# The 31-tap depthwise convolution: its multiplies and adds redistributed over ScalarE, GpSimd and VectorE, with the buffers and semaphores that support the new split

A Trainium2 kernel in raw Bass, reviewed for correctness before it was run.

## The reference

~~~python
import math
import jax, jax.numpy as jnp
from jax import lax
import numpy as np
D_MODEL = 1024
BATCH = 1
SEQ = 256
DEPTH = 2
CHUNK = 64
WINDOW = 128
N_HEADS = 16
N_KV_HEADS = 4
HEAD_DIM = 64
GQA_GROUP = N_HEADS // N_KV_HEADS
ATTN_WIDTH = N_HEADS * HEAD_DIM
KV_WIDTH = N_KV_HEADS * HEAD_DIM
CONV_CH = 1024
CONV_WIDTH = 31
SC_CH = 1024
SC_WIDTH = 3
N_BRANCH = 3
FFN_HIDDEN = int(math.ceil(8 * D_MODEL / 3 / 256)) * 256
PLE_DIM = 256
N_BUCKETS = 32
MAX_DISTANCE = 128
EPS = 1e-6
NEG_INF = -1e30
IN_SPLITS = [ATTN_WIDTH, KV_WIDTH, KV_WIDTH, 2 * CONV_CH, SC_CH, SC_CH, SC_CH, N_BRANCH * D_MODEL]
IN_COLS = sum(IN_SPLITS)
kernel_name = "hybrid_gated_swa_conformer_shortconv_trunk"
def rmsnorm(x, g):
    x32 = x.astype(jnp.float32)
    y = x32 * lax.rsqrt(jnp.mean(x32 * x32, axis=-1, keepdims=True) + EPS)
    return (y * g.astype(jnp.float32)).astype(x.dtype)
def layernorm(x, g, b):
    x32 = x.astype(jnp.float32)
    mu = jnp.mean(x32, axis=-1, keepdims=True)
    var = jnp.mean(jnp.square(x32 - mu), axis=-1, keepdims=True)
    y = (x32 - mu) * lax.rsqrt(var + EPS)
    return (y * g.astype(jnp.float32) + b.astype(jnp.float32)).astype(x.dtype)
def t5_bucket(rel):
    half = N_BUCKETS // 2
    exact = half // 2
    ret = jnp.where(rel > 0, half, 0)
    n = jnp.abs(rel)
    large = exact + (jnp.log(jnp.maximum(n, 1).astype(jnp.float32) / exact)
                     / math.log(MAX_DISTANCE / exact) * (half - exact)).astype(jnp.int32)
    large = jnp.minimum(large, half - 1)
    return ret + jnp.where(n < exact, n, large)
def band_rel_bias(table):
    i = jnp.arange(CHUNK)[:, None]
    j = jnp.arange(2 * CHUNK)[None, :]
    rel = j - CHUNK - i
    bias = table[t5_bucket(rel)]
    bias = jnp.transpose(bias, (2, 0, 1)).astype(jnp.float32)
    return bias.reshape(N_KV_HEADS, GQA_GROUP, CHUNK, 2 * CHUNK)
def window_attention(q, k, v, sinks, bias):
    b, s, _ = q.shape
    nc = s // CHUNK
    q = q.reshape(b, nc, CHUNK, N_KV_HEADS, GQA_GROUP, HEAD_DIM)
    k = k.reshape(b, nc, CHUNK, N_KV_HEADS, HEAD_DIM)
    v = v.reshape(b, nc, CHUNK, N_KV_HEADS, HEAD_DIM)
    def band(t):
        prev = jnp.pad(t, ((0, 0), (1, 0), (0, 0), (0, 0), (0, 0)))[:, :-1]
        return jnp.concatenate([prev, t], axis=2)
    kb, vb = band(k), band(v)
    logits = jnp.einsum('bnigrd,bnjgd->bngrij', q, kb).astype(jnp.float32) * (HEAD_DIM ** -0.5)
    logits = logits + bias
    valid = (jnp.arange(nc)[:, None] > 0) | (jnp.arange(2 * CHUNK)[None, :] >= CHUNK)
    logits = jnp.where(valid[None, :, None, None, None, :], logits, NEG_INF)
    sink_col = jnp.broadcast_to(
        sinks.astype(jnp.float32).reshape(N_KV_HEADS, GQA_GROUP)[None, None, :, :, None, None],
        logits.shape[:-1] + (1,))
    probs = jax.nn.softmax(jnp.concatenate([logits, sink_col], axis=-1), axis=-1)[..., :-1]
    out = jnp.einsum('bngrij,bnjgd->bnigrd', probs.astype(vb.dtype), vb)
    return out.reshape(b, s, ATTN_WIDTH)
def causal_dwconv(x, w):
    kw, c = w.shape
    return lax.conv_general_dilated(
        x, w[:, None, :].astype(x.dtype), window_strides=(1,), padding=[(kw - 1, 0)],
        dimension_numbers=('NWC', 'WIO', 'NWC'), feature_group_count=c)
def setup_inputs(seed: int = 0) -> dict:
    key = jax.random.key(seed)
    ks = jax.random.split(key, 24)
    f32 = jnp.float32
    def nrm(k, shape, scale):
        return jax.random.normal(k, shape, f32) * scale
    def gain(k, shape):
        return 1.0 + 0.05 * jax.random.normal(k, shape, f32)
    L = DEPTH
    return {
        "x": jax.random.normal(ks[0], (BATCH, SEQ, D_MODEL), f32),
        "p": jax.random.normal(ks[1], (L, BATCH, SEQ, PLE_DIM), f32),
        "rel_table": nrm(ks[2], (N_BUCKETS, N_HEADS), 0.5),
        "norm_mix": gain(ks[3], (L, D_MODEL)),
        "w_in": nrm(ks[4], (L, D_MODEL, IN_COLS), D_MODEL ** -0.5),
        "attn_sinks": nrm(ks[5], (L, N_HEADS), 0.5),
        "w_attn_out": nrm(ks[6], (L, ATTN_WIDTH, D_MODEL), ATTN_WIDTH ** -0.5),
        "conv_dw": nrm(ks[7], (L, CONV_WIDTH, CONV_CH), CONV_WIDTH ** -0.5),
        "conv_dw_bias": nrm(ks[8], (L, CONV_CH), 0.02),
        "conv_ln_gain": gain(ks[9], (L, CONV_CH)),
        "conv_ln_bias": nrm(ks[10], (L, CONV_CH), 0.02),
        "w_conv_out": nrm(ks[11], (L, CONV_CH, D_MODEL), CONV_CH ** -0.5),
        "sc_conv": nrm(ks[12], (L, SC_WIDTH, SC_CH), SC_WIDTH ** -0.5),
        "w_sc_out": nrm(ks[13], (L, SC_CH, D_MODEL), SC_CH ** -0.5),
        "w_mix_out": nrm(ks[14], (L, D_MODEL, D_MODEL), D_MODEL ** -0.5),
        "norm_ffn": gain(ks[15], (L, D_MODEL)),
        "w_ffn_gate": nrm(ks[16], (L, D_MODEL, FFN_HIDDEN), D_MODEL ** -0.5),
        "w_ffn_up": nrm(ks[17], (L, D_MODEL, FFN_HIDDEN), D_MODEL ** -0.5),
        "w_ffn_down": nrm(ks[18], (L, FFN_HIDDEN, D_MODEL), FFN_HIDDEN ** -0.5),
        "w_ple": nrm(ks[19], (L, PLE_DIM, D_MODEL), PLE_DIM ** -0.5),
        "norm_ple": gain(ks[20], (L, D_MODEL)),
        "w_ple_gate": nrm(ks[21], (L, D_MODEL, D_MODEL), D_MODEL ** -0.5),
        "norm_final": gain(ks[22], (D_MODEL,)),
    }
def reference(x, p, rel_table, norm_mix, w_in, attn_sinks, w_attn_out, conv_dw, conv_dw_bias,
              conv_ln_gain, conv_ln_bias, w_conv_out, sc_conv, w_sc_out, w_mix_out, norm_ffn,
              w_ffn_gate, w_ffn_up, w_ffn_down, w_ple, norm_ple, w_ple_gate, norm_final):
    b, s, d = x.shape
    bias = band_rel_bias(rel_table)
    offs = np.cumsum(IN_SPLITS)[:-1].tolist()
    for i in range(DEPTH):
        h = rmsnorm(x, norm_mix[i])
        proj = h @ w_in[i]
        q, k, v, cglu, sc_b, sc_c, sc_h, gates = jnp.split(proj, offs, axis=-1)
        y_a = window_attention(q, k, v, attn_sinks[i], bias) @ w_attn_out[i]
        ca, cb = jnp.split(cglu, 2, axis=-1)
        c = ca * jax.nn.sigmoid(cb)
        c = causal_dwconv(c, conv_dw[i]) + conv_dw_bias[i]
        c = jax.nn.silu(layernorm(c, conv_ln_gain[i], conv_ln_bias[i]))
        y_b = c @ w_conv_out[i]
        y_c = (sc_b * causal_dwconv(sc_c * sc_h, sc_conv[i])) @ w_sc_out[i]
        g = jax.nn.sigmoid(gates.reshape(b, s, N_BRANCH, d))
        mix = g[:, :, 0] * y_a + g[:, :, 1] * y_b + g[:, :, 2] * y_c
        x = x + mix @ w_mix_out[i]
        h2 = rmsnorm(x, norm_ffn[i])
        x = x + (jax.nn.silu(h2 @ w_ffn_gate[i]) * (h2 @ w_ffn_up[i])) @ w_ffn_down[i]
        gate = jax.nn.sigmoid(rmsnorm(x, norm_ple[i]) @ w_ple_gate[i])
        x = x + (p[i] @ w_ple[i]) * gate
    return rmsnorm(x, norm_final)
_drawn_inputs = setup_inputs
def setup_inputs(seed=0):
    import zlib
    import numpy as np
    out = dict(_drawn_inputs(seed))
    spreads = {}
    factors = {'attn_sinks': 8.0, 'conv_dw_bias': 3.298, 'conv_ln_bias': 7.046, 'norm_ple': 5.539}
    for name, (base, spread) in spreads.items():
        noise = np.random.default_rng([zlib.crc32(name.encode()), seed]).standard_normal(out[name].shape)
        drawn = base * np.exp(spread * noise) if base else spread * noise
        out[name] = __import__('jax').numpy.asarray(drawn.astype(out[name].dtype))
    for name, factor in factors.items():
        out[name] = (out[name] * factor).astype(out[name].dtype)
    return out
~~~

## The kernel before

This version passed the check below.

Parts that the change does not touch are left out, as marked.

~~~python
from contextlib import ExitStack
import numpy as np
import concourse.bass as bass
from concourse import mybir
F32 = mybir.dt.float32
F32R = mybir.dt.float32r
ACT = mybir.ActivationFunctionType
ALU = mybir.AluOpType
AX_X = mybir.AxisListType.X
P = 128
D_MODEL = 1024
SEQ = 256
DEPTH = 2
CHUNK = 64
N_HEADS = 16
N_KV_HEADS = 4
HEAD_DIM = 64
CONV_WIDTH = 31
SC_WIDTH = 3
FFN_HIDDEN = 2816
PLE_DIM = 256
N_BUCKETS = 32
MAX_DISTANCE = 128
EPS = 1e-6
NEG_INF = -1e30
DT = D_MODEL // P
FT = FFN_HIDDEN // P
PT = PLE_DIM // P
QT = N_HEADS * HEAD_DIM // P
KT = N_KV_HEADS * HEAD_DIM // P
TB = SEQ // P
CPAD = CONV_WIDTH - 1
SPAD = SC_WIDTH - 1
BPC = 16
RING = 4
RAW_RING = 2
BANKS = 4
FA = 12
FB = FT - FA
SECTIONS = [("cglu", 2 * DT, DT), ("qkv", 2 * KT + QT, DT), ("sc", 3 * DT, DT), ("attn_out", 2 * DT, DT),
# ... lines 41 to 49 left out
STRIPS, CHUNKS = _s, _b // BPC
assert CHUNKS % RING == 0 and STRIPS % BANKS == 0
USES = STRIPS // BANKS
G_MIX, G_FFN, G_PLE, CONV_B, LN_G, LN_B = (DT * i for i in range(6))
SC_W = 6 * DT
CONV_W = SC_W + SC_WIDTH * DT
NPRM = CONV_W + CONV_WIDTH * DT
REL = 2 * SEQ // 2 + CHUNK
KEYS = P + CHUNK
POOL_CONV = (0, 3, 6)
EARLY_CONV = (1, 2, 4)
LATE_CONV = (5, 7)
POOL_STEP = 3
POOL_STEPS = len(POOL_CONV) * (2 * CONV_WIDTH - 1)
CGLU_TAPS, QKV_TAPS, ATTN_TAPS, SC_TAPS = 7, 8, 6, 7
def _tap_order():
    order, done = [], [0] * DT
    for chunk in range(DT + (2 * KT + QT) // 2):
        for _ in range(CGLU_TAPS if chunk < DT else QKV_TAPS):
            left = [t for t in EARLY_CONV if t <= chunk and done[t] < CONV_WIDTH]
            if left:
                t = min(left, key=lambda u: done[u] if u != (order[-1][0] if order else None) else done[u] + .5)
                order.append((t, done[t]))
                done[t] += 1
# ... lines 74 to 77 left out
CGLU_DONE, DVE_TAPS = _tap_order()
EARLY_TAPS = CONV_WIDTH * len(EARLY_CONV)
MEAN_AT, VAR_AT = 3, 6
AMID = 3
PLE_AHEAD = 3
def build(nc, x, p, wstream, prm, gfin, sink_rows, table, onehot, ident, out):
    ctx = ExitStack()
    with ctx:
        def sb(name, shape, dt=F32):
            return ctx.enter_context(nc.sbuf_tensor(name, shape, dt))
        def sem(name):
            return ctx.enter_context(nc.semaphore(name))
        psum = [ctx.enter_context(nc.psum_tensor(f"bank{i}", [P, 512], F32)) for i in range(8)]
# ... lines 91 to 98 left out
        hf = sb("hf", [P, 4, SEQ])
        sq = sb("sq", [P, 2, SEQ])
        sqsum = sb("sqsum", [P, SEQ])
        rstd = sb("rstd", [P, SEQ])
        gated = sb("gated", [P, 2, SEQ])
        prod = sb("prod", [P, 2, SEQ])
        part = hf[:, 2:4, :]
        ple_gates = [gated[:, 0, :], gated[:, 1, :], prod[:, 0, :], prod[:, 1, :]]
        cv = sb("cv", [P, DT, CPAD + SEQ])
        pacc = sb("pacc", [P, 2, SEQ])
        ptmp = sb("ptmp", [P, 3, SEQ])
        cacc = {1: psum[5][:, 0:SEQ], 2: psum[5][:, SEQ:2 * SEQ], 4: psum[7][:, 0:SEQ],
                5: psum[5][:, 0:SEQ], 7: psum[5][:, SEQ:2 * SEQ]}
        mu = sb("mu", [P, SEQ])
        sq_last = [mu[:, :], sq[:, 1, :]]
        z = sb("z", [P, 2, SPAD + SEQ])
        zacc = sb("zacc", [P, 2, SEQ])
        qm = sb("qm", [P, DT, SEQ])
        kk = sb("kk", [P, KT, SEQ])
        vv = part
        v_tok = sb("v_tok", [P, TB, KT * P])
        bias = sb("bias", [P, N_HEADS, KEYS])
        probs = sb("probs", [P, 2, 2, P + SEQ])
        probs_t = sb("probs_t", [P, 2, P + SEQ])
        o_tok = sb("o_tok", [P, TB, P])
        smx = sb("smx", [P, 2, TB, 2])
        snm = sb("snm", [P, 2, TB, 2])
        ssk = sb("ssk", [P, 2, TB, 2])
        ssum = sb("ssum", [P, 2, TB, 2])
        sden = sb("sden", [P, 2, TB, 2])
        srec = sb("srec", [P, 2, TB, 2])
        p_in = zacc
        prms = sb("prms", [P, DEPTH, NPRM])
        pool_w = sb("pool_w", [P, len(POOL_CONV), CONV_WIDTH])
        pool_b = sb("pool_b", [P, len(POOL_CONV)])
        gfs = sb("gfs", [P, DT])
        sinks = sb("sinks", [P, DEPTH, QT * 2 * TB])
        tab = sb("tab", [N_BUCKETS, N_HEADS])
        hot = ptmp[0:N_BUCKETS, :, :].rearrange("p a b -> p (a b)")[:, 0:REL]
        rel_bias = pacc[0:N_HEADS, :, :].rearrange("p a b -> p (a b)")[:, 0:REL]
        idt = sb("idt", [P, P])
        eps = sb("eps", [P, 1])
        unused = sb("unused", [P, 1])
        ones = sb("ones", [P, P])
        rel_dram = nc.dram_tensor("rel_bias_by_distance", (N_HEADS, REL), F32, kind="Internal").ap()
        rel_rows = nc.dram_tensor("rel_bias_rows", (N_HEADS, P, REL), F32, kind="Internal").ap()
        x_in = [sem("x_in0"), sem("x_in1")]
        p_loaded = sem("p_loaded")
        prm_in = sem("prm_in")
        idt_in = sem("idt_in")
        tab_in = sem("tab_in")
        sinks_in = sem("sinks_in")
        consts_set = sem("consts_set")
        dve_set = sem("dve_set")
        pool_prm = sem("pool_prm")
        rel_made = sem("rel_made")
        rel_copied = sem("rel_copied")
        rel_stored = sem("rel_stored")
        bias_in = sem("bias_in")
        bias_ready = sem("bias_ready")
        raw_loaded = [sem(f"raw_loaded{i}") for i in range(RAW_RING)]
        half_ready = sem("half_ready")
        hi_ready = sem("hi_ready")
        lo_ready = sem("lo_ready")
# ... lines 163 to 186 left out
        pv_done = sem("pv_done")
        o_ready = sem("o_ready")
        ot_done = sem("ot_done")
        attn_hi = sem("attn_hi")
        attn_lo = sem("attn_lo")
        zacc_step = sem("zacc_step")
        sc_hi = sem("sc_hi")
        sc_lo = sem("sc_lo")
        conv_step = sem("conv_step")
        pool_step = sem("pool_step")
        cmean_done = sem("cmean_done")
        mu_ready = sem("mu_ready")
        dev_ready = sem("dev_ready")
        csq_ready = sem("csq_ready")
        csum_step = sem("csum_step")
        cvar_done = sem("cvar_done")
        cstd_ready = sem("cstd_ready")
        crstd_ready = sem("crstd_ready")
        cz_ready = sem("cz_ready")
# ... lines 206 to 228 left out
        def _(sp):
            for k in range(2):
                sp.dma_start(xs[:, k * DT // 2:(k + 1) * DT // 2, :], x[:, k * DT // 2:(k + 1) * DT // 2, :]).then_inc(x_in[k], 16)
            for n in range(RAW_RING):
                sp.dma_start(w_raw[:, n, :], wstream[n]).then_inc(raw_loaded[n], 16)
            sp.dma_start(prms[:, :, :], prm).then_inc(prm_in, 16)
            with sp.Fori(1, DEPTH * CHUNKS // RAW_RING) as i:
                for j in range(RAW_RING):
# ... lines 237 to 243 left out
        def _(pe):
# ... lines 245 to 264 left out
            def strip_quad(L, s, blk, n):
                for k in range(DT):
                    for part in range(2):
                        pe.wait_ge(hlo_ready if part else hhi_ready, (L * 3 + n) * DT + k + 1)
                        for e in range(4):
                            if k == part == 0:
# ... lines 271 to 292 left out
            pe.wait_ge(tab_in, 32)
            nc.tensor.matmul(psum[5][0:N_HEADS, 0:REL], tab[:, :], hot, start=True, stop=True).then_inc(rel_made, 1)
            pe.wait_ge(consts_set, 1)
            pe.wait_ge(idt_in, 16)
            with pe.Fori(0, DEPTH) as L:
# ... lines 298 to 371 left out
                def tiles_ready(sm, base):
                    return lambda k: pe.wait_ge(sm, base + k + 1)
                with pe.Fori(0, 2) as i:
                    branch("attn_out", i, (act_hi, act_lo, 0), tiles_ready(attn_lo, L * QT))
                sc_src = (act_hi, act_lo, DT)
                branch("sc_out", 0, sc_src, tiles_ready(sc_lo, L * DT), js=range(MEAN_AT))
                pe.wait_ge(csum_step, L * 2 * (DT - 1) + DT - 1)
                nc.tensor.matmul(psum[4][:, 0:SEQ], ones[:, :], sqsum[:, :], start=True, stop=True).then_inc(cmean_done, 1)
                branch("sc_out", 0, sc_src, None, js=range(MEAN_AT, VAR_AT))
                pe.wait_ge(csum_step, L * 2 * (DT - 1) + 2 * (DT - 1))
                nc.tensor.matmul(psum[4][:, 0:SEQ], ones[:, :], sqsum[:, :], start=True, stop=True).then_inc(cvar_done, 1)
                branch("sc_out", 0, sc_src, None, js=range(VAR_AT, DT))
                with pe.Fori(0, 2) as i:
# ... lines 385 to 417 left out
        def _(act):
            act.dma_start(tab[:, :], table).then_inc(tab_in, 16)
            act.dma_start(hot, onehot).then_inc(tab_in, 16)
            act.dma_start(idt[:, :], ident).then_inc(idt_in, 16)
            act.dma_start(sinks[:, :, :], sink_rows).then_inc(sinks_in, 16)
            act.dma_start(gfs[:, :], gfin).then_inc(sinks_in, 16)
            def copy(o, i, **kw):
                return nc.scalar.activation(o, i, ACT.Identity, **kw)
            def round_chunk(L, n, after=None, dc=0, dn=0):
# ... lines 427 to 429 left out
                if after is not None:
                    act.wait_ge(strip_done, L * STRIPS + after)
                copy(w_hi[:, n % RING, :], w_raw[:, n % RAW_RING, :]).then_inc(hi_ready, 1)
            def load_root_table():
                nc.scalar.activation(unused[:, :], eps[:, :], ACT.Sqrt)
# ... lines 435 to 439 left out
            def root(q):
                act.wait_ge(ms_ready, q + 1)
                nc.scalar.activation(rstd[:, :], psum[4][:, 0:SEQ], ACT.Sqrt, bias=eps[:, :]).then_inc(std_ready, 1)
            def round_h(q):
                for t in range(DT):
                    act.wait_ge(hf_ready, q * DT + t + 1)
                    copy(h_hi[:, t, :], hf[:, t % 4, :]).then_inc(hhi_ready, 1)
            act.wait_ge(consts_set, 2)
            load_root_table()
# ... lines 449 to 453 left out
            for k in range(2):
                half = slice(k * BPC * P // 2, (k + 1) * BPC * P // 2)
                copy(w_hi[:, 0, half], w_raw[:, 0, half]).then_inc(hi_ready if k else half_ready, 1)
            root(0)
            round_chunk(0, 1)
            act.wait_ge(prm_in, 16)
            round_h(0)
            act.wait_ge(rel_made, 1)
            copy(rel_bias, psum[5][0:N_HEADS, 0:REL]).then_inc(rel_copied, 1)
            for n in range(RAW_RING, RING):
                round_chunk(0, n)
            with act.Fori(0, DEPTH) as L:
# ... lines 466 to 470 left out
                        round_chunk(L, c + RING, AFTER[c])
                    else:
                        round_chunk(L, c + RING, 2 * RING * i + AFTER[c], dn=(RING // RAW_RING) * i)
                def activate(u, s, func, partner, ds=0):
                    bank = s % BANKS
                    act.wait_ge(strip_done, L * STRIPS + 4 * ds + s + 1)
                    if partner is not None:
                        act.wait_ge(bank_read[partner % BANKS], L * USES + ds + partner // BANKS + 2)
                    nc.scalar.activation(gated[:, u % 2, :], psum[bank][:, 0:SEQ], func).then_inc(bank_read[bank], 1)
                with act.If(L > 0):
                    root(L * 3)
                    round_h(L * 3)
                    for n in range(RING // 2, RING):
                        round_chunk(L, n)
                for t in range(DT):
                    activate(t, 2 * t, ACT.Sigmoid, 2 * (t - 2) + 1 if t >= 2 else None)
                    if t > 0:
                        after_chunk(t - 1)
                for s in range(2 * KT + QT):
                    g = S0["qkv"] + s
                    wait_strip(act, L, g)
                    dst = kk[:, s, :] if s < KT else vv[:, s - KT, :] if s < 2 * KT else qm[:, s - 2 * KT, :]
                    copy(dst, psum[g % BANKS][:, 0:SEQ], scale=1.0 if s < 2 * KT else HEAD_DIM ** -0.5
                         ).then_inc(bank_read[g % BANKS], 1)
                    if s % 2:
                        after_chunk(C0["qkv"] + s // 2 - 1)
                act.wait_ge(vt_done, L + 1)
                copy(v_tok[:, :, :], psum[6][:, 0:TB * KT * P].rearrange("p (b f) -> p b f", b=TB)).then_inc(vtok_ready, 1)
                def exponentials(t):
                    r = t % 2
                    act.wait_ge(sm_ready, L * QT + t + 1)
                    nc.scalar.activation(sden[:, r, :, :], ssk[:, r, :, :], ACT.Exp)
                    for e in range(2):
                        for b in range(TB):
                            cols = slice(0, P) if b == 0 else slice(P + CHUNK, P + SEQ)
                            last = nc.scalar.activation(probs[:, r, e, cols], probs[:, r, e, cols], ACT.Exp,
                                                        bias=snm[:, r, b, e:e + 1], accum_out=ssum[:, r, b, e:e + 1])
                        last.then_inc(exp_done, 1)
                def copy_probs(t):
                    for e in range(2):
                        act.wait_ge(pt_done, L * 2 * QT + 2 * t + e + 1)
                        if t > 0:
                            act.wait_ge(pv_done, L * QT + t)
                        copy(probs_t[:, e, :], psum[6 + e][:, 0:P + SEQ]).then_inc(pt_copied, 1)
                def round_attn(t):
                    act.wait_ge(ot_done, L * QT + t + 1)
                    copy(act_hi[:, t, :], psum[7][:, 0:SEQ]).then_inc(attn_hi, 1)
                def round_sc(t):
                    g = S0["sc"] + 3 * t + 2
                    wait_read(act, L, g, g % BANKS)
                    copy(act_hi[:, DT + t, :], prod[:, t % 2, :]).then_inc(sc_hi, 1)
                for j in range(C0["attn_out"] - C0["sc"]):
                    after_chunk(C0["sc"] + j - 1)
                    if 0 <= j - 3 < QT:
                        round_attn(j - 3)
                    if 0 <= j - 1 < QT:
                        copy_probs(j - 1)
                    for s in (2 * j, 2 * j + 1):
                        t, kind = s // 3, s % 3
                        if kind == 0:
                            activate(DT + t, S0["sc"] + s, ACT.Identity, S0["sc"] + s - 5 if t >= 2 else 2 * (DT - 2 + t) + 1)
                        if kind == 1 and t >= 1:
                            round_sc(t - 1)
                    if j < QT:
                        exponentials(j)
                round_sc(DT - 1)
                def branch_gates(name, u0, j, partner, chunk=True):
                    activate(u0 + j, S0[name] + 2 * j, ACT.Sigmoid, partner)
                    if chunk:
                        after_chunk(C0[name] + j - 1)
                def dev_squares(t):
                    act.wait_ge(dev_ready, L * DT + t + 1)
                    if t >= 2:
                        act.wait_ge(csum_step, L * 2 * (DT - 1) + DT - 1 + max(1, t - 2))
                    nc.scalar.activation(sq[:, t % 2, :], cv[:, t, CPAD:], ACT.Square).then_inc(csq_ready, 1)
                def conv_silu(t):
                    act.wait_ge(cz_ready, L * DT + t + 1)
                    act.nop(nofuse=True)
                    nc.scalar.activation(cv[:, t, CPAD:], cv[:, t, CPAD:], ACT.Silu,
                                         scale=prms[:, L, LN_G + t:LN_G + t + 1],
                                         bias=prms[:, L, LN_B + t:LN_B + t + 1]).then_inc(csilu_ready, 1)
                def round_conv(t):
                    act.wait_ge(csilu_ready, L * DT + t + 1)
                    copy(act_hi[:, t, :], cv[:, t, CPAD:]).then_inc(conv_hi, 1)
                for j in range(DT):
                    branch_gates("attn_out", 2 * DT, j,
                                 S0["attn_out"] + 2 * (j - 2) + 1 if j >= 2 else S0["sc"] + 3 * (DT - 2 + j) + 1)
                for j in range(DT):
                    branch_gates("sc_out", 3 * DT, j, S0["sc_out"] + 2 * (j - 2) + 1, chunk=j < VAR_AT - 1 or j > VAR_AT)
                    if j == VAR_AT - 1:
                        load_root_table()
                        after_chunk(C0["sc_out"] + j - 1)
                    if j == MEAN_AT - 1:
                        act.wait_ge(cmean_done, L + 1)
                        copy(mu[:, :], psum[4][:, 0:SEQ]).then_inc(mu_ready, 1)
                    if MEAN_AT <= j < VAR_AT:
                        for t in range(DT):
                            if t * (VAR_AT - 1 - MEAN_AT) // DT == j - MEAN_AT:
                                dev_squares(t)
                    if j == VAR_AT - 1:
                        act.wait_ge(cvar_done, L + 1)
                        nc.scalar.activation(rstd[:, :], psum[4][:, 0:SEQ], ACT.Sqrt, bias=eps[:, :]).then_inc(cstd_ready, 1)
                        after_chunk(C0["sc_out"] + VAR_AT - 1)
                        for t in range(DT):
# ... lines 575 to 578 left out
                for j in range(DT):
                    branch_gates("conv_out", 4 * DT, j, S0["conv_out"] + 2 * (j - 2) + 1)
                    act.wait_ge(mix_ready, L * DT + j + 1)
                    copy(act_hi[:, DT + j, :], qm[:, j, :]).then_inc(mix_hi, 1)
                def strip_added(name):
                    return lambda t: wait_read(act, L, S0[name] + t, (S0[name] + t) % BANKS)
                for c in range(-1, DT // 2 - 1):
                    after_chunk(C0["mix_out"] + c)
# ... lines 587 to 589 left out
                after_chunk(C0["mix_out"] + DT // 2 - 1)
                def ffn_unit(name, f0, j, i=0, chunk=True):
                    ds = i * 2
                    s = S0[name] + 2 * j
# ... lines 594 to 598 left out
                    act.nop(nofuse=True)
                    copy(act_hi[:, j + i * RING, :], prod[:, j % 2, :]).then_inc(ffn_hi, 1)
                for j in range(RING):
                    ffn_unit("ffn_a", 0, j, chunk=j > 0)
# ... lines 603 to 612 left out
                act.wait_ge(p_loaded, (L + 1) * 16)
                copy(act_hi[:, FA:FA + PT, :], p_in[:, :, :]).then_inc(p_hi, 1)
                for c in range(-1, DT * FB // BPC - 1):
                    after_chunk(C0["down_b"] + c)
                square_last(strip_added("down_b"))
                for t in range(DT):
                    s = S0["ple"] + t
                    wait_strip(act, L, s)
                    copy(qm[:, t, :], psum[s % BANKS][:, 0:SEQ]).then_inc(bank_read[s % BANKS], 1)
                    if t == PLE_AHEAD - 1:
                        root(L * 3 + 2)
# ... lines 624 to 638 left out
        def _(dve):
# ... lines 640 to 661 left out
            def normalise_tiles(q, L, col):
# ... lines 663 to 665 left out
                for t in range(DT):
# ... lines 667 to 670 left out
                    nc.vector.scalar_tensor_tensor(out=hf[:, t % 4, :], in0=xs[:, t, :], in1=rstd[:, :],
                                                   scalar=prms[:, L, col + t:col + t + 1],
                                                   op0=ALU.mult, op1=ALU.mult).then_inc(hf_ready, 1)
                split(DT - 2)
                split(DT - 1)
            dve.wait_ge(sq0_ready, 1)
            nc.vector.tensor_tensor(qm[:, 0:2, :], qm[:, 0:2, :], qm[:, 2:4, :], ALU.add).then_inc(sq0_added, 1)
            dve.wait_ge(sq0_added, 1)
            nc.vector.tensor_tensor(sqsum[:, :], qm[:, 0, :], qm[:, 1, :], ALU.add).then_inc(sqsum_ready, 1)
            dve.wait_ge(sq0_ready, 2)
            for e in range(2):
                nc.vector.tensor_tensor(sq_last[e], qm[:, 4 + e, :], qm[:, 6 + e, :], ALU.add).then_inc(sq_ready, 1)
            dve.wait_ge(half_ready, 1)
            half = slice(0, BPC * P // 2)
# ... lines 685 to 690 left out
            low_chunk(0, 1)
            dve.wait_ge(prm_in, 16)
            normalise_tiles(0, 0, G_MIX)
            for n in range(2, RING):
                low_chunk(0, n)
            dve.wait_ge(sinks_in, 32)
            dve.wait_ge(dve_set, 1)
            with dve.Fori(0, DEPTH) as L:
                with dve.If(L > 0):
                    norm(L * 3, L, G_MIX)
                    for n in range(RING // 2, RING):
                        low_chunk(L, n)
                for b, t in enumerate(POOL_CONV):
                    nc.vector.tensor_copy(pool_w[:, b, :], prms[:, L, CONV_W + t * CONV_WIDTH:CONV_W + (t + 1) * CONV_WIDTH])
                nc.vector.tensor_copy(pool_b[:, :], prms[:, L, CONV_B:CONV_B + POOL_CONV[-1] + 1:POOL_STEP]
                                      ).then_inc(pool_prm, 1)
                def after_chunk(c, i=0):
                    if c + RING >= CHUNKS:
                        with dve.If(L < DEPTH - 1):
                            low_chunk(L, c + RING, AFTER[c])
                    elif isinstance(i, int):
                        low_chunk(L, c + RING, AFTER[c])
                    else:
                        low_chunk(L, c + RING, 2 * RING * i + AFTER[c], dn=RING * i)
                def gate_product(o, u, s, ds=0):
                    dve.wait_ge(strip_done, L * STRIPS + 4 * ds + s + 1)
                    dve.wait_ge(bank_read[(s - 1) % BANKS], L * USES + ds + (s - 1) // BANKS + 2)
                    nc.vector.tensor_tensor(o, psum[s % BANKS][:, 0:SEQ], gated[:, u % 2, :],
                                            ALU.mult).then_inc(bank_read[s % BANKS], 1)
                at = [0]
                def tap_count(t, k):
                    return L * len(DVE_TAPS) + DVE_TAPS.index((t, k)) + 1
                def taps(upto):
                    for a in range(at[0], upto):
                        t, k = DVE_TAPS[a]
# ... lines 726 to 746 left out
                def softmax(t):
# ... lines 748 to 763 left out
                    flat = [a[:, r, :, :].rearrange("p b e -> p (b e)") for a in (smx, snm, ssk)]
                    nc.vector.tensor_tensor(flat[0], flat[0], ns, ALU.max).then_inc(snm_ready, 1)
                    dve.wait_ge(snm_ready, (L * QT + t) * 2 + 1)
                    nc.vector.tensor_scalar(flat[1], flat[0], -1.0, None, ALU.mult).then_inc(snm_ready, 1)
                    nc.vector.tensor_tensor(flat[2], ns, flat[0], ALU.subtract).then_inc(sm_ready, 1)
                def denominators(t):
                    r = t % 2
                    dve.wait_ge(exp_done, L * 2 * QT + 2 * t + 2)
                    nc.vector.tensor_tensor(srec[:, r, :, :], sden[:, r, :, :], ssum[:, r, :, :], ALU.add).then_inc(den_ready, 1)
                    dve.wait_ge(den_ready, L * QT + t + 1)
                    nc.vector.reciprocal(smx[:, r, :, :], srec[:, r, :, :]).then_inc(rec_ready, 1)
                def normalise(t):
# ... lines 776 to 781 left out
                    nc.vector.tensor_tensor(o_tok[:, :, :].rearrange("p b (e d) -> p (b e) d", e=2),
                                            psum[6][:, 0:2 * P].rearrange("p (c d) -> p c d", d=HEAD_DIM), rec,
                                            ALU.mult).then_inc(o_ready, 1)
                def low_attn(t):
                    dve.wait_ge(attn_hi, L * QT + t + 1)
# ... lines 787 to 789 left out
                def short_conv(t, k):
                    w = prms[:, L, SC_W + t * SC_WIDTH + k:SC_W + t * SC_WIDTH + k + 1]
                    src = z[:, t % 2, k:k + SEQ]
                    if k == 0:
                        s = S0["sc"] + 3 * t + 1
                        wait_read(dve, L, s, s % BANKS)
                        if t >= 2:
                            wait_read(dve, L, s - 5, (s - 5) % BANKS)
                        nc.vector.tensor_scalar(zacc[:, t % 2, :], src, w, None, ALU.mult).then_inc(zacc_step, 1)
                    else:
                        dve.wait_ge(zacc_step, zstep(t, k - 1))
                        nc.vector.scalar_tensor_tensor(out=zacc[:, t % 2, :], in0=src, scalar=w, in1=zacc[:, t % 2, :],
                                                       op0=ALU.mult, op1=ALU.add).then_inc(zacc_step, 1)
                def low_sc(t):
                    dve.wait_ge(sc_hi, L * DT + t + 1)
                    low(act_lo[:, DT + t, :], prod[:, t % 2, :], act_hi[:, DT + t, :], sc_lo)
                for j in range(C0["attn_out"] - C0["sc"]):
# ... lines 807 to 817 left out
                    for s in (2 * j, 2 * j + 1):
# ... lines 819 to 825 left out
                        if kind == 2:
                            g = S0["sc"] + s
                            wait_strip(dve, L, g)
                            dve.wait_ge(zacc_step, zstep(t, SC_WIDTH - 1))
                            if t >= 2:
                                dve.wait_ge(sc_lo, L * DT + t - 1)
                            nc.vector.tensor_tensor(prod[:, t % 2, :], psum[g % BANKS][:, 0:SEQ], zacc[:, t % 2, :],
                                                    ALU.mult).then_inc(bank_read[g % BANKS], 1)
                low_sc(DT - 1)
                for j in range(DT):
                    gate_product(qm[:, j, :], 2 * DT + j, S0["attn_out"] + 2 * j + 1)
                    after_chunk(C0["attn_out"] + j - 1)
                    taps(EARLY_TAPS + ATTN_TAPS * (j + 1))
                for j in range(DT):
                    gate_product(part[:, j % 2, :], 3 * DT + j, S0["sc_out"] + 2 * j + 1)
                    wait_read(dve, L, S0["sc_out"] + 2 * j + 1, (S0["sc_out"] + 2 * j + 1) % BANKS)
                    nc.vector.tensor_tensor(qm[:, j, :], qm[:, j, :], part[:, j % 2, :], ALU.add).then_inc(mix_added, 1)
                    if j < VAR_AT - 1 or j > VAR_AT:
                        after_chunk(C0["sc_out"] + j - 1)
                    if j < MEAN_AT - 1:
                        taps(EARLY_TAPS + ATTN_TAPS * DT + SC_TAPS * (j + 1) if j < MEAN_AT - 2 else len(DVE_TAPS))
                    if j == MEAN_AT - 1:
                        dve.wait_ge(mu_ready, L + 1)
                        for t in range(DT):
                            nc.vector.tensor_tensor(cv[:, t, CPAD:], cv[:, t, CPAD:], mu[:, :], ALU.subtract).then_inc(dev_ready, 1)
                    if j == VAR_AT - 1:
                        dve.wait_ge(cstd_ready, L + 1)
                        nc.vector.reciprocal(rstd[:, :], rstd[:, :]).then_inc(crstd_ready, 1)
                        dve.wait_ge(crstd_ready, L + 1)
                        for t in range(DT):
                            nc.vector.tensor_tensor(cv[:, t, CPAD:], cv[:, t, CPAD:], rstd[:, :], ALU.mult).then_inc(cz_ready, 1)
                        after_chunk(C0["sc_out"] + VAR_AT - 2)
                        after_chunk(C0["sc_out"] + VAR_AT - 1)
# ... lines 859 to 862 left out
                for j in range(DT):
# ... lines 864 to 866 left out
                    wait_read(dve, L, s, s % BANKS)
                    nc.vector.tensor_tensor(qm[:, j, :], qm[:, j, :], part[:, j % 2, :], ALU.add).then_inc(mix_ready, 1)
                    dve.wait_ge(mix_hi, L * DT + j + 1)
                    low(act_lo[:, DT + j, :], qm[:, j, :], act_hi[:, DT + j, :], mix_lo)
                    after_chunk(C0["conv_out"] + j - 1)
                def add_strip(name, t):
                    s = S0[name] + t
                    wait_strip(dve, L, s)
                    nc.vector.tensor_tensor(xs[:, t, :], psum[s % BANKS][:, 0:SEQ], xs[:, t, :],
                                            ALU.add).then_inc(bank_read[s % BANKS], 1)
                after_chunk(C0["mix_out"] - 1)
                for t in range(DT):
# ... lines 879 to 883 left out
                after_chunk(C0["mix_out"] + DT // 2 - 1)
                def ffn_unit(name, f0, j, i=0, chunk=True):
                    ds = i * 2
                    s = S0[name] + 2 * j
# ... lines 888 to 922 left out
                for t in range(DT):
                    s = S0["ple_gate"] + t
                    wait_read(dve, L, s, s % BANKS)
                    nc.vector.tensor_tensor(qm[:, t, :], qm[:, t, :], ple_gates[t % 4], ALU.mult).then_inc(ple_prod, 1)
                    if t % 2 or t == DT - 2:
                        for u in (t - 1, t) if t < DT - 2 else (t,):
                            dve.wait_ge(ple_prod, L * DT + u + 1)
                            nc.vector.tensor_tensor(xs[:, u, :], xs[:, u, :], qm[:, u, :], ALU.add).then_inc(ple_added, 1)
                    if t in (3, DT - 1):
                        after_chunk(C0["ple_gate"] + (t > 3))
            inverse(3 * DEPTH)
            for t in range(DT):
                nc.vector.scalar_tensor_tensor(out=xs[:, t, :], in0=xs[:, t, :], scalar=gfs[:, t:t + 1], in1=rstd[:, :],
                                               op0=ALU.mult, op1=ALU.mult).then_inc(out_ready, 1)
        @block.gpsimd
        def _(pool):
            def sum_squares(q, ready):
                base = (q - 1) * (2 * DT - 6)
                for t in range(DT - 2):
                    ready(t)
                    if t > 0:
                        pool.wait_ge(sqsum_step, base + 2 * t - 1)
                    o = sq[:, 0, :] if t else sqsum[:, :]
                    nc.gpsimd.tensor_tensor(o, xs[:, t, :], xs[:, t, :], ALU.mult).then_inc(sqsum_step, 1)
                    if t > 0:
                        pool.wait_ge(sqsum_step, base + 2 * t)
                        nc.gpsimd.tensor_tensor(sqsum[:, :], sqsum[:, :], sq[:, 0, :], ALU.add
                                                ).then_inc(sqsum_step if t < DT - 3 else sqsum_ready, 1)
            pool.wait_ge(rel_copied, 1)
            pool.dma_start(rel_dram, rel_bias).then_inc(rel_stored, 16)
            pool.wait_ge(rel_stored, 16)
            pool.dma_start(rel_rows, bass.AP(tensor=rel_dram.tensor, offset=0, ap=[[REL, N_HEADS], [0, P], [1, REL]])
                           ).then_inc(rel_stored, 16)
            pool.wait_ge(rel_stored, 32)
            skewed = bass.AP(tensor=rel_rows.tensor, offset=P - 1, ap=[[REL - 1, P], [P * REL, N_HEADS], [1, KEYS]])
            pool.dma_start(bias[:, :, :], skewed).then_inc(bias_in, 16)
            pool.wait_ge(bias_in, 16)
            nc.gpsimd.memset(bias[0:CHUNK, :, P:KEYS], NEG_INF).then_inc(bias_ready, 1)
            pool.wait_ge(bias_ready, 1)
            nc.gpsimd.memset(bias[CHUNK:P, :, 0:CHUNK], NEG_INF).then_inc(bias_ready, 1)
            pool.wait_ge(bias_ready, 2)
            pool.wait_ge(dve_set, 1)
            pool.wait_ge(prm_in, 16)
            with pool.Fori(0, DEPTH) as L:
                pool.wait_ge(pool_prm, L + 1)
                for b, t in enumerate(POOL_CONV):
                    base = L * POOL_STEPS + b * (2 * CONV_WIDTH - 1)
                    if b:
                        pool.wait_ge(pool_step, base)
                    wait_read(pool, L, 2 * t + 1, (2 * t + 1) % BANKS)
                    pool.nop(nofuse=True)
                    nc.gpsimd.tensor_scalar(pacc[:, 0, :], cv[:, t, 0:SEQ], pool_w[:, b, 0:1], pool_b[:, b:b + 1],
                                            ALU.mult, ALU.add).then_inc(pool_step, 1)
                    for k in range(1, CONV_WIDTH + 1):
                        if k < CONV_WIDTH:
                            nc.gpsimd.tensor_scalar(ptmp[:, k % 3, :], cv[:, t, k:k + SEQ], pool_w[:, b, k:k + 1], 0.0,
                                                    ALU.mult, ALU.add).then_inc(pool_step, 1)
                        if k > 1:
                            pool.wait_ge(pool_step, base + 2 * k - 2)
                            o = pacc[:, 0, :] if k < CONV_WIDTH else cv[:, t, CPAD:]
                            nc.gpsimd.tensor_tensor(o, pacc[:, 0, :], ptmp[:, (k - 1) % 3, :], ALU.add).then_inc(pool_step, 1)
                pool.wait_ge(pool_step, (L + 1) * POOL_STEPS)
                for n, t in enumerate(POOL_CONV[1:] + EARLY_CONV + LATE_CONV):
                    if t == EARLY_CONV[0]:
                        pool.wait_ge(conv_step, L * len(DVE_TAPS) + EARLY_TAPS)
                    if t == LATE_CONV[0]:
                        pool.wait_ge(conv_step, (L + 1) * len(DVE_TAPS))
                    if n:
                        pool.wait_ge(csum_step, L * 2 * (DT - 1) + n)
                    a = sqsum[:, :] if n else cv[:, POOL_CONV[0], CPAD:]
                    nc.gpsimd.tensor_tensor(sqsum[:, :], a, cv[:, t, CPAD:], ALU.add).then_inc(csum_step, 1)
                for t in range(DT):
                    if t >= 1:
# ... lines 996 to 998 left out
                        a = sq[:, 0, :] if t == 1 else sqsum[:, :]
                        nc.gpsimd.tensor_tensor(sqsum[:, :], a, sq[:, t % 2, :], ALU.add).then_inc(csum_step, 1)
                s = S0["sc"] + 3 * DT - 1
                wait_read(pool, L, s, s % BANKS)
                pool.nop(nofuse=True)
                pool.dma_start(p_in[:, :, :], p[:, L, :, :]).then_inc(p_loaded, 16)
                def strip_added(name):
                    return lambda t: wait_read(pool, L, S0[name] + t, (S0[name] + t) % BANKS)
                sum_squares(L * 3 + 1, strip_added("mix_out"))
                sum_squares(L * 3 + 2, strip_added("down_b"))
# ... lines 1009 to 1065 left out
def kernel(**inputs):
# ... lines 1067 to 1085 left out
    for name in arrays:
        arrays[name] = np.ascontiguousarray(arrays[name])
        args.append(nc.dram_tensor(f"in_{name}", arrays[name].shape, mybir.dt.from_np(arrays[name].dtype),
                                   kind="ExternalInput").ap())
    args.append(nc.dram_tensor("out_y", (P, DT, SEQ), F32, kind="ExternalOutput").ap())
# ... lines 1091 to 1095 left out
~~~

## The change

GpSimd used to do both the tap products and the running sum for three channel tiles, and VectorE did the other five tiles. The change has ScalarE form each tap product as an Identity activation with a per-partition weight, with the bias folded into tap 0. The products go through the four-slot ring `cprod`, and GpSimd only adds. GpSimd can then carry five tiles (0, 3, 4, 5, 6) and VectorE keeps 1, 2 and 7. ScalarE's products are spread over the cglu, qkv, sc and attn_out sections so they fill its idle time.

~~~diff
--- before.py
+++ after.py
@@ -55,14 +55,17 @@
 CONV_W = SC_W + SC_WIDTH * DT
 NPRM = CONV_W + CONV_WIDTH * DT
 REL = 2 * SEQ // 2 + CHUNK
 KEYS = P + CHUNK
-POOL_CONV = (0, 3, 6)
-EARLY_CONV = (1, 2, 4)
-LATE_CONV = (5, 7)
-POOL_STEP = 3
-POOL_STEPS = len(POOL_CONV) * (2 * CONV_WIDTH - 1)
-CGLU_TAPS, QKV_TAPS, ATTN_TAPS, SC_TAPS = 7, 8, 6, 7
+POOL_CONV = (0, 3, 4, 5, 6)
+EARLY_CONV = (1, 2)
+LATE_CONV = (7,)
+POOL_ADDS = CONV_WIDTH - 1
+POOL_STEPS = len(POOL_CONV) * POOL_ADDS
+PRODUCTS = len(POOL_CONV) * CONV_WIDTH
+PROD_RING = 4
+CGLU_TAPS, QKV_TAPS, ATTN_TAPS = 5, 5, 4
+CGLU_PRODUCTS, QKV_PRODUCTS, SC_PRODUCTS = 4, 4, 6
 def _tap_order():
     order, done = [], [0] * DT
     for chunk in range(DT + (2 * KT + QT) // 2):
         for _ in range(CGLU_TAPS if chunk < DT else QKV_TAPS):
@@ -104,12 +107,11 @@
         prod = sb("prod", [P, 2, SEQ])
         part = hf[:, 2:4, :]
         ple_gates = [gated[:, 0, :], gated[:, 1, :], prod[:, 0, :], prod[:, 1, :]]
         cv = sb("cv", [P, DT, CPAD + SEQ])
-        pacc = sb("pacc", [P, 2, SEQ])
-        ptmp = sb("ptmp", [P, 3, SEQ])
-        cacc = {1: psum[5][:, 0:SEQ], 2: psum[5][:, SEQ:2 * SEQ], 4: psum[7][:, 0:SEQ],
-                5: psum[5][:, 0:SEQ], 7: psum[5][:, SEQ:2 * SEQ]}
+        pacc = sb("pacc", [P, SEQ])
+        cprod = sb("cprod", [P, PROD_RING, SEQ])
+        cacc = {1: psum[5][:, 0:SEQ], 2: psum[5][:, SEQ:2 * SEQ], 7: psum[5][:, 0:SEQ]}
         mu = sb("mu", [P, SEQ])
         sq_last = [mu[:, :], sq[:, 1, :]]
         z = sb("z", [P, 2, SPAD + SEQ])
         zacc = sb("zacc", [P, 2, SEQ])
@@ -128,15 +130,13 @@
         sden = sb("sden", [P, 2, TB, 2])
         srec = sb("srec", [P, 2, TB, 2])
         p_in = zacc
         prms = sb("prms", [P, DEPTH, NPRM])
-        pool_w = sb("pool_w", [P, len(POOL_CONV), CONV_WIDTH])
-        pool_b = sb("pool_b", [P, len(POOL_CONV)])
         gfs = sb("gfs", [P, DT])
         sinks = sb("sinks", [P, DEPTH, QT * 2 * TB])
         tab = sb("tab", [N_BUCKETS, N_HEADS])
-        hot = ptmp[0:N_BUCKETS, :, :].rearrange("p a b -> p (a b)")[:, 0:REL]
-        rel_bias = pacc[0:N_HEADS, :, :].rearrange("p a b -> p (a b)")[:, 0:REL]
+        hot = cprod[0:N_BUCKETS, 0:2, :].rearrange("p a b -> p (a b)")[:, 0:REL]
+        rel_bias = cprod[0:N_HEADS, 2:4, :].rearrange("p a b -> p (a b)")[:, 0:REL]
         idt = sb("idt", [P, P])
         eps = sb("eps", [P, 1])
         unused = sb("unused", [P, 1])
         ones = sb("ones", [P, P])
@@ -149,9 +149,8 @@
         tab_in = sem("tab_in")
         sinks_in = sem("sinks_in")
         consts_set = sem("consts_set")
         dve_set = sem("dve_set")
-        pool_prm = sem("pool_prm")
         rel_made = sem("rel_made")
         rel_copied = sem("rel_copied")
         rel_stored = sem("rel_stored")
         bias_in = sem("bias_in")
@@ -192,8 +191,9 @@
         zacc_step = sem("zacc_step")
         sc_hi = sem("sc_hi")
         sc_lo = sem("sc_lo")
         conv_step = sem("conv_step")
+        prod_ready = sem("prod_ready")
         pool_step = sem("pool_step")
         cmean_done = sem("cmean_done")
         mu_ready = sem("mu_ready")
         dev_ready = sem("dev_ready")
@@ -476,8 +476,25 @@
                     act.wait_ge(strip_done, L * STRIPS + 4 * ds + s + 1)
                     if partner is not None:
                         act.wait_ge(bank_read[partner % BANKS], L * USES + ds + partner // BANKS + 2)
                     nc.scalar.activation(gated[:, u % 2, :], psum[bank][:, 0:SEQ], func).then_inc(bank_read[bank], 1)
+                made = [0]
+                def added(n):
+                    b, k = divmod(n, CONV_WIDTH)
+                    return L * POOL_STEPS + b * POOL_ADDS + max(k, 1)
+                def conv_products(upto):
+                    for n in range(made[0], min(upto, PRODUCTS)):
+                        b, k = divmod(n, CONV_WIDTH)
+                        t = POOL_CONV[b]
+                        if k == 0:
+                            wait_read(act, L, 2 * t + 1, (2 * t + 1) % BANKS)
+                        if n >= PROD_RING:
+                            act.wait_ge(pool_step, added(n - PROD_RING))
+                        act.nop(nofuse=True)
+                        w = CONV_W + t * CONV_WIDTH + k
+                        copy(cprod[:, n % PROD_RING, :], cv[:, t, k:k + SEQ], scale=prms[:, L, w:w + 1],
+                             **(dict(bias=prms[:, L, CONV_B + t:CONV_B + t + 1]) if k == 0 else {})).then_inc(prod_ready, 1)
+                        made[0] = n + 1
                 with act.If(L > 0):
                     root(L * 3)
                     round_h(L * 3)
                     for n in range(RING // 2, RING):
@@ -485,16 +502,19 @@
                 for t in range(DT):
                     activate(t, 2 * t, ACT.Sigmoid, 2 * (t - 2) + 1 if t >= 2 else None)
                     if t > 0:
                         after_chunk(t - 1)
+                        conv_products(CGLU_PRODUCTS * t)
+                before_qkv, before_sc = CGLU_PRODUCTS * (DT - 1), CGLU_PRODUCTS * (DT - 1) + QKV_PRODUCTS * (KT + QT // 2)
                 for s in range(2 * KT + QT):
                     g = S0["qkv"] + s
                     wait_strip(act, L, g)
                     dst = kk[:, s, :] if s < KT else vv[:, s - KT, :] if s < 2 * KT else qm[:, s - 2 * KT, :]
                     copy(dst, psum[g % BANKS][:, 0:SEQ], scale=1.0 if s < 2 * KT else HEAD_DIM ** -0.5
                          ).then_inc(bank_read[g % BANKS], 1)
                     if s % 2:
                         after_chunk(C0["qkv"] + s // 2 - 1)
+                        conv_products(before_qkv + QKV_PRODUCTS * (s // 2 + 1))
                 act.wait_ge(vt_done, L + 1)
                 copy(v_tok[:, :, :], psum[6][:, 0:TB * KT * P].rearrange("p (b f) -> p b f", b=TB)).then_inc(vtok_ready, 1)
                 def exponentials(t):
                     r = t % 2
@@ -524,16 +544,19 @@
                     if 0 <= j - 3 < QT:
                         round_attn(j - 3)
                     if 0 <= j - 1 < QT:
                         copy_probs(j - 1)
+                    conv_products(before_sc + SC_PRODUCTS * j + SC_PRODUCTS // 2)
                     for s in (2 * j, 2 * j + 1):
                         t, kind = s // 3, s % 3
                         if kind == 0:
                             activate(DT + t, S0["sc"] + s, ACT.Identity, S0["sc"] + s - 5 if t >= 2 else 2 * (DT - 2 + t) + 1)
                         if kind == 1 and t >= 1:
                             round_sc(t - 1)
                     if j < QT:
                         exponentials(j)
+                    conv_products(before_sc + SC_PRODUCTS * (j + 1))
+                before_attn = before_sc + SC_PRODUCTS * (C0["attn_out"] - C0["sc"])
                 round_sc(DT - 1)
                 def branch_gates(name, u0, j, partner, chunk=True):
                     activate(u0 + j, S0[name] + 2 * j, ACT.Sigmoid, partner)
                     if chunk:
@@ -554,8 +577,9 @@
                     copy(act_hi[:, t, :], cv[:, t, CPAD:]).then_inc(conv_hi, 1)
                 for j in range(DT):
                     branch_gates("attn_out", 2 * DT, j,
                                  S0["attn_out"] + 2 * (j - 2) + 1 if j >= 2 else S0["sc"] + 3 * (DT - 2 + j) + 1)
+                    conv_products(before_attn + -(-(PRODUCTS - before_attn) * (j + 1) // DT))
                 for j in range(DT):
                     branch_gates("sc_out", 3 * DT, j, S0["sc_out"] + 2 * (j - 2) + 1, chunk=j < VAR_AT - 1 or j > VAR_AT)
                     if j == VAR_AT - 1:
                         load_root_table()
@@ -699,12 +723,8 @@
                 with dve.If(L > 0):
                     norm(L * 3, L, G_MIX)
                     for n in range(RING // 2, RING):
                         low_chunk(L, n)
-                for b, t in enumerate(POOL_CONV):
-                    nc.vector.tensor_copy(pool_w[:, b, :], prms[:, L, CONV_W + t * CONV_WIDTH:CONV_W + (t + 1) * CONV_WIDTH])
-                nc.vector.tensor_copy(pool_b[:, :], prms[:, L, CONV_B:CONV_B + POOL_CONV[-1] + 1:POOL_STEP]
-                                      ).then_inc(pool_prm, 1)
                 def after_chunk(c, i=0):
                     if c + RING >= CHUNKS:
                         with dve.If(L < DEPTH - 1):
                             low_chunk(L, c + RING, AFTER[c])
@@ -834,17 +854,15 @@
                 low_sc(DT - 1)
                 for j in range(DT):
                     gate_product(qm[:, j, :], 2 * DT + j, S0["attn_out"] + 2 * j + 1)
                     after_chunk(C0["attn_out"] + j - 1)
-                    taps(EARLY_TAPS + ATTN_TAPS * (j + 1))
+                    taps(min(EARLY_TAPS + ATTN_TAPS * (j + 1), len(DVE_TAPS)))
                 for j in range(DT):
                     gate_product(part[:, j % 2, :], 3 * DT + j, S0["sc_out"] + 2 * j + 1)
                     wait_read(dve, L, S0["sc_out"] + 2 * j + 1, (S0["sc_out"] + 2 * j + 1) % BANKS)
                     nc.vector.tensor_tensor(qm[:, j, :], qm[:, j, :], part[:, j % 2, :], ALU.add).then_inc(mix_added, 1)
                     if j < VAR_AT - 1 or j > VAR_AT:
                         after_chunk(C0["sc_out"] + j - 1)
-                    if j < MEAN_AT - 1:
-                        taps(EARLY_TAPS + ATTN_TAPS * DT + SC_TAPS * (j + 1) if j < MEAN_AT - 2 else len(DVE_TAPS))
                     if j == MEAN_AT - 1:
                         dve.wait_ge(mu_ready, L + 1)
                         for t in range(DT):
                             nc.vector.tensor_tensor(cv[:, t, CPAD:], cv[:, t, CPAD:], mu[:, :], ALU.subtract).then_inc(dev_ready, 1)
@@ -961,27 +979,18 @@
             pool.wait_ge(bias_ready, 1)
             nc.gpsimd.memset(bias[CHUNK:P, :, 0:CHUNK], NEG_INF).then_inc(bias_ready, 1)
             pool.wait_ge(bias_ready, 2)
             pool.wait_ge(dve_set, 1)
-            pool.wait_ge(prm_in, 16)
             with pool.Fori(0, DEPTH) as L:
-                pool.wait_ge(pool_prm, L + 1)
                 for b, t in enumerate(POOL_CONV):
-                    base = L * POOL_STEPS + b * (2 * CONV_WIDTH - 1)
-                    if b:
-                        pool.wait_ge(pool_step, base)
-                    wait_read(pool, L, 2 * t + 1, (2 * t + 1) % BANKS)
-                    pool.nop(nofuse=True)
-                    nc.gpsimd.tensor_scalar(pacc[:, 0, :], cv[:, t, 0:SEQ], pool_w[:, b, 0:1], pool_b[:, b:b + 1],
-                                            ALU.mult, ALU.add).then_inc(pool_step, 1)
-                    for k in range(1, CONV_WIDTH + 1):
-                        if k < CONV_WIDTH:
-                            nc.gpsimd.tensor_scalar(ptmp[:, k % 3, :], cv[:, t, k:k + SEQ], pool_w[:, b, k:k + 1], 0.0,
-                                                    ALU.mult, ALU.add).then_inc(pool_step, 1)
-                        if k > 1:
-                            pool.wait_ge(pool_step, base + 2 * k - 2)
-                            o = pacc[:, 0, :] if k < CONV_WIDTH else cv[:, t, CPAD:]
-                            nc.gpsimd.tensor_tensor(o, pacc[:, 0, :], ptmp[:, (k - 1) % 3, :], ALU.add).then_inc(pool_step, 1)
+                    for k in range(1, CONV_WIDTH):
+                        n = b * CONV_WIDTH + k
+                        pool.wait_ge(prod_ready, L * PRODUCTS + n + 1)
+                        if n > 1:
+                            pool.wait_ge(pool_step, L * POOL_STEPS + b * POOL_ADDS + k - 1)
+                        a = cprod[:, (n - 1) % PROD_RING, :] if k == 1 else pacc[:, :]
+                        o = pacc[:, :] if k < POOL_ADDS else cv[:, t, CPAD:]
+                        nc.gpsimd.tensor_tensor(o, a, cprod[:, n % PROD_RING, :], ALU.add).then_inc(pool_step, 1)
                 pool.wait_ge(pool_step, (L + 1) * POOL_STEPS)
                 for n, t in enumerate(POOL_CONV[1:] + EARLY_CONV + LATE_CONV):
                     if t == EARLY_CONV[0]:
                         pool.wait_ge(conv_step, L * len(DVE_TAPS) + EARLY_TAPS)
~~~

## The check

The check is the build for the chip, then a run in the instruction-level simulator with its race detector on. The run must end, and the outputs must be finite and agree with the reference within bounds. The ways it can end:

A. it passes
B. a data race: two accesses to the same memory (SBUF, PSUM or DRAM) that nothing orders, a PSUM bank conflict among them
C. a semaphore race: a wait that different increments can meet, or an increment or clear that is not ordered with a wait and can change what the wait sees
D. deadlock or hang: instructions wait on each other for ever, whether the build finds the cycle, the simulator stops, or the run times out
E. NaN or inf turns up in an output or on the way
F. wrong values: finite, but they differ from the reference by more than the check allows
G. a read of memory that was never written or still holds another tile's data, or an access out of bounds
H. the build refuses the kernel: no space, an operand or instruction that the hardware rules do not allow, or a check of the builder such as low-precision accumulation
I. the chip stops the program with an error

## The review, before the run

**Product counts.** `PRODUCTS` is 5·31 = 155 and `POOL_STEPS` is 5·30 = 150. ScalarE has issued 28 products by the end of cglu, 52 after qkv (28 + 4·6), 124 after sc (52 + 6·12), and 155 after attn_out (the ceiling of 31·8/8 adds 31). GpSimd waits for `prod_ready` at `L * PRODUCTS + n + 1`, up to (L+1)·155, so the totals match in each layer.

**Ring in steady state.** Product n waits for `added(n - PROD_RING)`. Products with k = 0 or 1 are consumed by add 1, and product k by add k, which is `max(k, 1)`. The four slots are safe from n = 4 on.

**Ring across layers.** Products 0..3 of L = 1 carry no pool wait. ScalarE has by then waited for `cmean_done`. PE raised that after `csum_step`, and GpSimd raised `csum_step` only after `pool_step >= (L + 1) * POOL_STEPS`. This is ordered.

**Accumulator and `cv`.** Every add except the first waits for the previous `pool_step`, across tiles too, so `pacc` is safe. The last add of a tile overwrites `cv[:, t, CPAD:]` only after `prod_ready` for k = 30, so ScalarE's shifted reads have ended. Those reads follow `wait_read(act, L, 2 * t + 1, ...)`, which is VectorE's gate product. ScalarE has already waited for `prm_in`.

**VectorE taps.** Early taps are 62. The schedule offers 7·5 + 6·5 = 65, so both early tiles finish. Late taps reach min(62 + 32, 93) = 93 by the end of attn_out. Tile 7 reuses tile 1's half of bank 5 on the same engine, after tile 1 ends. The channel sum has 4 + 2 + 1 = 7 = DT − 1 steps, which is what `csum_step` expects.

**Deadlock.** ScalarE waits for older adds, and GpSimd waits for products ScalarE can already issue. GpSimd's setup needs only `rel_copied` and `dve_set`. No cycle was found.

**Space and numerics.** `pacc` loses one row, `cprod` has one more than `ptmp`, and `pool_w` and `pool_b` go. The sum has the same terms in the same order, with the bias in the first.

**Setup scratch that shares the ring: least trusted.** `hot` now lies in slots 0 and 1, and `rel_bias` in `cprod[0:N_HEADS, 2:4, :]`. With REL = 320, `rel_bias` covers all of slot 2 and 64 columns of slot 3, on partitions 0–15.

- `hot` is safe. PE reads it, and ScalarE waits for `rel_made` before going on.
- `rel_bias` is written by ScalarE (`rel_copied`) and then read by `pool.dma_start(rel_dram, rel_bias).then_inc(rel_stored, 16)`. In the code shown, only GpSimd waits for `rel_stored`.

Before the change, `rel_bias` sat in `pacc`. GpSimd itself overwrote that buffer, after its own `rel_stored` wait. Now ScalarE overwrites it.

In L = 0, `conv_products(CGLU_PRODUCTS * t)` with t = 1 issues n = 0..3. The guard `if n >= PROD_RING` skips the pool wait for all four. Product 2 writes all of slot 2 and product 3 all of slot 3.

ScalarE's only acquired order there is PE's first strips (`strip_done`), a loaded weight chunk and strip 1's gate product from VectorE, plus the earlier startup waits. None of the visible VectorE or PE waits before that point depends on GpSimd. `bias_ready` matters only to the softmax, much later. The first ScalarE wait on GpSimd is at n = 4 (`pool_step >= 1`), two writes too late.

The Trainium skill's page on DMA bandwidth and descriptors gives the completion semaphore as the ordering a kernel author has for a DMA. Nothing carries that completion to ScalarE. The DMA's read of `rel_bias` and the writes of products 2 and 3 are therefore unordered.

In time the DMA probably finishes first, since three weight-chunk roundings and the first strips lie between. Values would then be right, and only a detector that asks for real ordering objects. An unseen ScalarE wait on `rel_stored` would close this, but the old layout gave no reason for one.

Chances: A 13%, B 77%, C 2%, D 3%, E 1%, F 2%, G 1%, H 1%, I 0%.

Forecast: B

## The result

The version failed with a data race.

~~~text
RaceCondition: Single-core race (core 0)
WRITE(cprod) without proper synchronization with prior op READ(cprod) that updates rel_stored to 16, but this WRITE only waited on rel_stored >= 0. The prior op is SDMA packets on SWDGE queue 0 (qPoolDynamic) engines 0,1,2,3,4,5,6,7,8,9,10,11,12,13,14,15 (#0 on engine 0).
Prior Instruction I-11598 :  PL DMACopy wait:S[rel_copied]>=1 out=[dt.float32@rel_bias_by_distance_set:[[320, 16], [1, 320]]] in=[dt.float32@cprod_set+512:[[1024, 16], [1, 320]]] queue=qPoolDynamic mode=Copy oob_is_err=True cce_op=AluOpType.bypass single_packet=False ant_dge_precooked=False  update:S[rel_stored]+=16
Current Instruction I-5058 : ACT Activation out=[dt.float32@cprod_set+512:[[1024, 128], [1, 256]]] in=[dt.float32@cv_set+2:[[2288, 128], [1, 256]], 0, dt.float32@prms_set:R[Activation_tmp_5056][[640, 128], [1, 1]], 0] func=ActivationFunctionType.Identity  update:S[prod_ready]++1
~~~

## The repair

A later version passed the same check. Against the failing version:

~~~diff
--- before.py
+++ after.py
@@ -129,19 +129,19 @@
         ssum = sb("ssum", [P, 2, TB, 2])
         sden = sb("sden", [P, 2, TB, 2])
         srec = sb("srec", [P, 2, TB, 2])
         p_in = zacc
         prms = sb("prms", [P, DEPTH, NPRM])
         gfs = sb("gfs", [P, DT])
         sinks = sb("sinks", [P, DEPTH, QT * 2 * TB])
         tab = sb("tab", [N_BUCKETS, N_HEADS])
         hot = cprod[0:N_BUCKETS, 0:2, :].rearrange("p a b -> p (a b)")[:, 0:REL]
-        rel_bias = cprod[0:N_HEADS, 2:4, :].rearrange("p a b -> p (a b)")[:, 0:REL]
+        rel_bias = zacc[0:N_HEADS, :, :].rearrange("p a b -> p (a b)")[:, 0:REL]
         idt = sb("idt", [P, P])
         eps = sb("eps", [P, 1])
         unused = sb("unused", [P, 1])
         ones = sb("ones", [P, P])
         rel_dram = nc.dram_tensor("rel_bias_by_distance", (N_HEADS, REL), F32, kind="Internal").ap()
         rel_rows = nc.dram_tensor("rel_bias_rows", (N_HEADS, P, REL), F32, kind="Internal").ap()
         x_in = [sem("x_in0"), sem("x_in1")]
         p_loaded = sem("p_loaded")
         prm_in = sem("prm_in")
~~~

## Why

The change puts setup scratch and a working ring in the same bytes. `rel_bias = cprod[0:N_HEADS, 2:4, :].rearrange("p a b -> p (a b)")[:, 0:REL]` starts at slot 2 of the four-slot ring. A partition of `cprod` holds 4·256 = 1024 elements, so slot 2 starts at element 512. With REL = 320 the scratch covers elements 512 to 831 on 16 partitions, which is all of slot 2 and 64 columns of slot 3.

The tool's prior operation is exactly that. It is the DMA from `cprod_set+512:[[1024, 16], [1, 320]]`, the line `pool.dma_start(rel_dram, rel_bias).then_inc(rel_stored, 16)`. The current operation writes `cprod_set+512:[[1024, 128], [1, 256]]` and reads `cv_set+2`. That input is tile 0 shifted by two, so the write is product n = 2.

The order of events on ScalarE in the first layer is as follows.

1. `copy(rel_bias, psum[5][0:N_HEADS, 0:REL]).then_inc(rel_copied, 1)` fills the scratch. GpSimd then issues the DMA and waits for `rel_stored`.
2. ScalarE goes on through its chunk roundings into the loop. At t = 1, `conv_products(CGLU_PRODUCTS * t)` issues n = 0 to 3.
3. `if n >= PROD_RING` skips the `pool_step` wait for all four. The ring is treated as empty, although the DMA may still be reading slots 2 and 3.

The first wait that would carry GpSimd's progress, and with it the completed `rel_stored` wait, is at n = 4. Hence the message that the write "only waited on rel_stored >= 0". The second layer is ordered, because ScalarE has by then passed `cmean_done`, which follows GpSimd's sums.

The old version kept `rel_bias` in `pacc`. GpSimd overwrote that buffer itself, after its own `pool.wait_ge(rel_stored, 16)`. Moving the scratch into a buffer that ScalarE overwrites first removed that order.

The repair is one line, `rel_bias = zacc[0:N_HEADS, :, :]...`. Its 512 columns hold the 320 needed. ScalarE's products no longer touch the scratch, so this conflict is removed and not merely hidden.

The next visible writer of `zacc` is VectorE's `short_conv`, in the sc section. By then ScalarE has passed `pool_step` waits in cglu and qkv, and GpSimd raises `pool_step` only after its `rel_stored` wait. VectorE's sc products depend on what ScalarE reads there, so a chain plausibly reaches `short_conv`. The lines that form `z`, and any VectorE wait on `bias_ready`, are left out, so the exact link is not shown. The clean run says that the detector accepted the order.

`hot` stays in slots 0 and 1 in the repair. `rel_made` already protects it.

An alternative is `act.wait_ge(rel_stored, 16)` before the first write to slot 2 (not run). The evidence does not settle whether product 3 would have been reported next, or whether the two accesses ever met in time.

## On a chip

Nothing would hold ScalarE back on a chip either: the Trainium skill's page on DMA bandwidth and descriptors makes the completion semaphore the ordering a kernel has for a DMA, and the code shown gives ScalarE no wait that carries it before products 2 and 3. If the DMA read late, tap products would enter the distance-bias table, and attention in both layers would use them. By the code the DMA probably wins the race, because three chunk roundings and the first strips lie between, and no chip run is shown.

## The review in hindsight

The review named the fault and the letter. The deciding step was to ask who overwrites the scratch now: "GpSimd itself overwrote that buffer, after its own `rel_stored` wait. Now ScalarE overwrites it." It then took the ring's guard at its smallest n, and saw that products 2 and 3 are issued without a `pool_step` wait and that the first wait comes at n = 4, "two writes too late". The tool's operands are that pair: the DMA from element 512 and product 2.

It also separated likely timing from ordering. It expected correct values and still forecast the race, because only a real ordering edge would satisfy the detector. It kept open one thing that the left-out lines could have changed, an unseen ScalarE wait on `rel_stored`. No real flaw shows in the part that decided the forecast.

## What to carry to other kernels

When scratch is moved into another buffer, list the first writers of those bytes after the scratch is last read, and for each find the wait by which its engine learns that the read has ended. A wait held by the engine that issued the DMA does not by itself cover a different engine that overwrites the source. A ring guard of the form `n >= RING` assumes that every slot is free at the start, so check what occupied each slot before the first fill.
